# A change to a kernel

A Trainium2 kernel in Tile for eight cores. Each change is traced through the code before it is run; then its result is given, and at the end why.

## The inputs

From the reference program:

~~~python
D_MODEL = 1024
BATCH = 1
SEQ = 512
DEPTH = 1
CHUNK = 64
Q_BLOCK = 128
PLE_DIM = 256
D_MIX = D_MODEL
D_ATTN = D_MIX // 2
D_CONV = D_MIX - D_ATTN
N_HEADS_A = 4
HEAD_DIM_V = D_ATTN // N_HEADS_A
HEAD_DIM_QK = HEAD_DIM_V // 2
CONV_WIDTH = 3
N_IN_PARTS = 8
D_IN = 4 * D_ATTN + 4 * D_CONV
EPS = 1e-6
SUBLN_EPS = 1e-5
DEPTH_2 = 2
N_A_LAYERS = DEPTH_2 // 2
N_B_LAYERS = DEPTH_2 - N_A_LAYERS
CHUNK_2 = 128
A_WIDTH = 2 * D_MODEL
A_GROUPS = 8
A_GROUP_CH = A_WIDTH // A_GROUPS
HEAD_DIM = 64
N_Q_HEADS = D_MODEL // HEAD_DIM
N_KV_HEADS = 4
Q_PER_KV = N_Q_HEADS // N_KV_HEADS
B_WIDTH = N_Q_HEADS * HEAD_DIM
KV_WIDTH = N_KV_HEADS * HEAD_DIM
WINDOW = 128
BLOCK = 128
_drawn_inputs = setup_float32
def setup_float32(seed=0):
    out = dict(first_inputs(seed))
    for name, value in second_inputs(seed + 1).items():
        if name != "x":
            out[name + "_2"] = value
    return out
def setup_float32(seed=0):
    import zlib
    import numpy as np
    out = dict(_drawn_inputs(seed))
    spreads = {}
    factors = {'lambda_k1': 2.773,
     'lambda_q2': 2.922,
     'subln_gain': 13.305,
     'post_norm_gain': 8.912,
     'ple_norm_gain': 17.183,
     'a_ln_g_2': 17.826,
     'a_ln_b_2': 42.163,
     'a_b_s_2': 4.994,
     'a_pre_g_2': 2.682,
     'a_post_g_2': 4.545,
     'kv_norm_g_2': 3.906,
     'b_sinks_2': 30.096,
     'b_pre_g_2': 4.098,
     'b_post_g_2': 17.644}
    for name, (base, spread) in spreads.items():
        noise = np.random.default_rng([zlib.crc32(name.encode()), seed]).standard_normal(out[name].shape)
        drawn = base * np.exp(spread * noise) if base else spread * noise
        out[name] = __import__('jax').numpy.asarray(drawn.astype(out[name].dtype))
    for name, factor in factors.items():
        out[name] = (out[name] * factor).astype(out[name].dtype)
    return out
def setup_inputs():
    return {k: jnp.asarray(v).astype(jnp.bfloat16) for k, v in setup_float32(0).items()}
~~~

## The kernel

This version passes the check below. Parts that the changes do not touch are left out, as marked.

~~~python
# ... lines 1 to 6 stand in the diff
F32 = mybir.dt.float32
AF = mybir.ActivationFunctionType
OP = mybir.AluOpType
AX = mybir.AxisListType
NEG = -1.0e30
ALL = ("core_a", "core_b", "hbm")
def input_shard_spec():
    return {
        "conv_w": (None, None, ALL),
        "a_w_s_2": (None, ALL, None, None),
        "a_b_s_2": (None, ALL, None),
# ... lines 18 to 24 stand in the diff
             gv="h8", vall="h8", kall="b8", vn="v2", pw="v2", hxb="c8", x1b="c8", h2="c8", kl="sg", vl="zs", h3r="f8b",
             gu0="f0", gu1="f1", th0="f2", th1="f4", su0="f5", su1="f7b", zt0="f3", zt1="f7")
def _tables():
    bf = ml_dtypes.bfloat16
    t = np.arange(128)[:, None]
    s = np.arange(128)[None, :]
# ... lines 31 to 38 left out
    hi = np.zeros((128, 8, 192), np.float32)
# ... lines 40 to 54 left out
def kernel(tc, ins, outs):
    nc = tc.nc
    V, S, G, T, SY = nc.vector, nc.scalar, nc.gpsimd, nc.tensor, nc.sync
    out = outs[0]
    RG = [list(range(8))]
    pid = nc.partition_id()
# ... lines 61 to 67 left out
    ET = mybir.EngineType
    def bc_in(ap, n):
        return ap.unsqueeze(2).to_broadcast([ap.shape[0], ap.shape[1], n])
    def bc_mid(ap, n):
        return ap.unsqueeze(1).to_broadcast([ap.shape[0], n, ap.shape[1]])
    pair = np.tile(np.eye(64, dtype=np.float32), (2, 2))
    pair_d = nc.inline_tensor(pair, name="tab_pair")
    with tc.manual_schedule(engines={ET.PE, ET.Activation, ET.DVE, ET.Pool, ET.SP}), tc.sbuf_pool(name="w", bufs=1) as wp, tc.sbuf_pool(name="a", bufs=1) as ap_, \
            tc.sbuf_pool(name="r", bufs=2) as rp, tc.psum_pool(name="ps", bufs=8) as pp:
        def ps(dt=F32, name="bank"):
            return pp.tile([128, 512 if dt == F32 else 1024], dt, name=name, tag="b")
        def at(shape, dt, name, tag=None):
            return ap_.tile(shape, dt, name=name, tag=tag or SHARE.get(name, name))
        xt = at([128, 4, 1024], BF, "xt")
        xd = ins["x"][0].rearrange("(t p) d -> p t d", p=128)
        ident = at([128, 128], BF, "ident")
# ... lines 84 to 88 left out
        S.dma_start(out=ident[:], in_=eye_d[:, :])
        S.dma_start(out=gr1[0:8, :], in_=ins["pre_norm_gain"][0].rearrange("(k p) -> k p", p=128))
        S.dma_start(out=gr1[8:11, 64:128], in_=ins["conv_w"][0])
# ... lines 92 to 94 left out
        def wdma(out, in_, after=None, lim=3):
            d = SY.dma_start(out=out, in_=in_)
            for t in ([after] if after is not None else []) + ([sent[-lim]] if len(sent) >= lim else []):
                tc.add_manual_dep(d.ins, t.ins.name, SYNC, reason="weight pacing")
            sent.append(d)
        def wload(name, shape, src, n=1, tag=None, dst=None, after=None, lim=3, lo=0, hi=None):
            w = dst if dst is not None else wp.tile(shape, BF, name=name, tag=tag or name)
            step = shape[1] // n
            for i in range(lo, n if hi is None else hi):
                wdma(w[:, i * step:(i + 1) * step, :], src[:, i * step:(i + 1) * step, :], after=after if i == lo else None, lim=lim)
            return w
# ... lines 106 to 110 left out
        qa = at([66, 512], HF, "qa")
        ka = at([66, 512], HF, "ka")
# ... lines 113 to 119 left out
        SY.dma_start(out=wA[:, :, 384:512],
                     in_=wid[:, bass.ds((pid // 2) * 128 + 1024, 128)].rearrange("(k p) c -> p k c", p=128))
        SY.dma_start(out=corr[:], in_=corr_d[bass.ds(pid, 1), :, :].rearrange("o p s -> (o p) s"))
        SY.dma_start(out=ka[64:66, :], in_=alibi_d[bass.ds(pid, 1), :, :].rearrange("o p s -> (o p) s"))
        for col, base in ((4, 2048), (5, 3584)):
            wa_col(col, base)
        SY.dma_start(out=xo[:], in_=ins["x"][0][bass.ds(pid * 64, 64), :])
        SY.dma_start(out=po[:], in_=ins["p"][0, 0][bass.ds(pid * 64, 64), :])
        w1 = wp.tile([128, 8, 1024], BF, name="w1", tag="w1")
        w_oa = w1[:, 0:4, :]
        w_ple = w1[:, 4:6, :]
        wload("w_za", [128, 8, 512], wid[:, 1536:2048].rearrange("(k p) c -> p k c", p=128), 2, dst=w_za)
        wload("w_ple", [128, 2, 1024], ins["w_ple_proj"][0].rearrange("(k p) c -> p k c", p=128), dst=w_ple)
        wod = ins["w_out"][0]
        w_oc = wp.tile([128, 8, 1024], BF, name="w_oc", tag="w2")
        for i in range(2):
# ... lines 136 to 147 stand in the diff
        lamr = at([128, 4, 64], BF, "lamr")
        for i, nm in enumerate(["lambda_q1", "lambda_q2", "lambda_k1", "lambda_k2"]):
            G.dma_start(out=lamr[:, i, :], in_=ins[nm][0:1, :].to_broadcast([128, 64]))
        for i, nm in enumerate(["post_norm_gain", "ple_norm_gain", "a_pre_g_2", "a_post_g_2", None, "b_pre_g_2"]):
            src = ins["kv_norm_g_2"][:] if nm is None else ins[nm][0]
            G.dma_start(out=gr[8 * i:8 * (i + 1), :], in_=src.rearrange("(k p) -> k p", p=128))
        G.dma_start(out=gr[64:65, :], in_=ins["subln_gain"][0:1, :])
        G.dma_start(out=gr[65:67, :], in_=ins["a_ln_g_2"][0].rearrange("(k p) -> k p", p=128))
        G.dma_start(out=gr[67:69, :], in_=ins["a_ln_b_2"][0].rearrange("(k p) -> k p", p=128))
        idh = at([128, 128], HF, "idh")
        ones = at([128, 128], BF, "ones")
        V.memset(ones[:], 1.0)
        zer = at([128, 512], BF, "zer")
        V.memset(zer[:], 0.0)
        eps6 = at([128, 1], F32, "eps6")
# ... lines 163 to 174 stand in the diff
                T.matmul(b[:, 0:w], zer[:, 0:128], zer[:, 0:w], start=True, stop=True, skip_group_check=True)
        warm(9)
        gp = ps(BF)
        T.transpose(gp[:, 0:128], gr1[:], ident[:])
        gains1 = at([128, 11], F32, "gains1")
        V.tensor_copy(gains1[:], gp[:, 0:11])
        g_pre = gains1[:, 0:8]
        cw = gains1[:, 8:11]
# ... lines 183 to 234 stand in the diff
            for k in range(8):
                T.matmul(b[:, 0:512], wA[:, k, col * 128:(col + 1) * 128], hT[:, k, :], start=(k == 0), stop=(k == 7))
            return b
        def mmT(w, rhs_list, ncol=8, off=0, bank=None):
            b = bank if bank is not None else ps()
            for c in range(ncol):
                for i, (k, r) in enumerate(rhs_list):
                    T.matmul(b[:, c * 64:(c + 1) * 64], w[:, k, off + c * 128:off + (c + 1) * 128], r, start=(i == 0), stop=(i == len(rhs_list) - 1))
            return b
        def k3(b, n=8):
# ... lines 245 to 265 stand in the diff
            cv = at([128, 512], F32, "cv")
            G.tensor_scalar(cv[64:128, :], gsb[64:128, 0:512], cw[64:128, 0:1], None, OP.mult)
            cv1 = at([128, 512], F32, "cvb")
            G.tensor_scalar(cv1[64:128, :], gsb[64:128, 1:513], cw[64:128, 1:2], None, OP.mult)
            G.tensor_tensor(cv[64:128, :], cv[64:128, :], cv1[64:128, :], OP.add)
            IO = [3, 2, 1, 0]
# ... lines 272 to 275 left out
            for i in IO:
                n = (i + 1) * 128
                sbk[i] = ps()
                T.matmul(sbk[i][:, 0:n], qa[:, i * 128:n], ka[:, 0:n], start=True, stop=False)
                T.matmul(sbk[i][:, i * 128:n], ident[:], corr[:], start=False, stop=True)
            b3 = proj(2)
            zb = mmT(w_za, [(k, hxb[:, k, :]) for k in range(8)], ncol=4)
            for i in IO:
                n = (i + 1) * 128
                V.tensor_reduce(ngm[:, i:i + 1], sbk[i][:, 0:n], AX.X, OP.max, negate=True)
            for i in IO:
                n = (i + 1) * 128
# ... lines 288 to 296 stand in the diff
                V.tensor_scalar(pr[i][:], pr[i][:], den[:, i:i + 1], None, OP.mult)
                if i == 1:
                    V.scalar_tensor_tensor(cv[64:128, :], gsb[64:128, 2:514], cw[64:128, 2:3], cv[64:128, :], OP.mult, OP.add)
            cvb = at([128, 512], F32, "cvb")
            G.tensor_tensor(cvb[64:128, :], cv[64:128, :], bh[64:128, :], OP.mult)
            oT = ps()
            warm(4, oT)
            pt = {}
            for i in IO:
                tbs[i] = ps(HF)
                for j in range(i + 1):
                    T.transpose(tbs[i][:, j * 128:(j + 1) * 128], pr[i][:, j * 128:(j + 1) * 128], idh[:])
            zt = at([128, 512], F32, "zt")
            m1c = at([128, 8, 64], BF, "m1c")
            for i in IO:
                n = (i + 1) * 128
                pt[i] = at([128, n], HF, "pt%d" % i)
                if i in (2,):
                    S.copy(pt[i][:], tbs[i][:, 0:n])
                else:
# ... lines 317 to 323 stand in the diff
            n1 = cc.remote_dma_broadcast_einops(rcc[64:128], m1c[64:128], remote_sem=cc.sems[0], rearrange="R p S f -> S p R f")
            n2 = cc.remote_dma_broadcast_einops(rca[:], m1a[:], remote_sem=cc.sems[1], rearrange="R p S f -> S p R f")
# ... lines 326 to 331 stand in the diff
        for k in range(2):
            T.transpose(tp[:, 512 + k * 64:512 + (k + 1) * 64], po[:, k * 128:(k + 1) * 128], ident[0:64, 0:64])
        for k in range(8):
            T.transpose(tp[:, k * 64:(k + 1) * 64], xo[:, k * 128:(k + 1) * 128], ident[0:64, 0:64])
        gains = at([128, 72], F32, "gains")
        V.tensor_copy(gains[:], gp[:, 0:72])
        g_post, g_ple, g_apre, g_apost, g_kv, g_bpre = [gains[:, 8 * i:8 * i + 8] for i in range(6)]
        pT = at([128, 2, 64], BF, "pT")
        V.tensor_copy(fl(pT[:]), tp[:, 512:640])
        eb = mmT(w_ple, [(k, pT[:, k, :]) for k in range(2)])
# ... lines 342 to 358 left out
        x0 = at([128, 8, 64], F32, "x0")
        def rstd2(banks, scale, name):
            b = ps()
            for i, src in enumerate(banks):
                sq = rp.tile([128, 4, 64], BF, name="sq", tag="sq")
# ... lines 364 to 368 left out
            S.activation(r[:], r[:], AF.Exp, scale=-0.5)
            return r
        def open2():
            bs = [ps(), ps()]
            for b in bs:
                T.matmul(b[:, 0:256], zer[:, 0:128], zer[:, 0:256], start=True, stop=False, skip_group_check=True)
            return bs
        def acc2(bs, w, ks, last, kb=0, p0=0, p1=128):
            for h in range(2):
                for c in range(4):
                    for i, (k, r) in enumerate(ks):
# ... lines 380 to 387 stand in the diff
        rv = rca[:].rearrange("p (h m) f -> p h m f", m=2)
        dd = at([128, 4, 64], F32, "dd")
        i_dd = V.scalar_tensor_tensor(dd[:], rv[:, :, 1, :], neglam[:], rv[:, :, 0, :], OP.mult, OP.add)
        dsq = at([128, 4, 64], BF, "dsq")
        S.activation(dsq[:], dd[:], AF.Square)
        sb = ps()
        T.matmul(sb[:, 0:256], ones[:], fl(dsq[:]), start=True, stop=True)
        V.scalar_tensor_tensor(dd[:], dd[:], g_sub[:], zs[:], OP.mult, OP.mult)
        rd = at([128, 4, 64], F32, "rd")
        S.activation(fl(rd[:]), sb[:, 0:256], AF.Ln, bias=eps5[:], scale=1.0 / 128)
        S.activation(rd[:], rd[:], AF.Exp, scale=-0.5)
        at_b = at([128, 4, 64], HF, "at_b")
        V.tensor_tensor(at_b[:], dd[:], rd[:], OP.mult)
        e_sb = at([128, 8, 64], F32, "e_sb")
# ... lines 402 to 420 stand in the diff
        def norm_res(banks, g, res, rname, tname, oname):
            t = at([128, 8, 64], F32, tname)
            o = at([128, 8, 64], F32, oname)
            r = rstd2([v3(b) for b in banks], 1.0 / 1024, rname)
# ... lines 425 to 457 stand in the diff
        h2 = at([128, 8, 64], BF, "h2")
        h2a = at([128, 8, 8, 64], BF, "h2a")
        for h in range(2):
            V.tensor_tensor(h2[:, H[h], :], t2[:, H[h], :], bc_mid(r2[:], 4), OP.mult)
        S.preload_act_table_set("gelu_apprx_tanh_and_others")
        with tc.collective(replica_groups=RG, shared_outs=[h2a[:]], sems=2) as cc:
            ns = [cc.remote_dma_broadcast_einops(h2a[:, :, H[h], :], h2[:, H[h], :], remote_sem=cc.sems[h], repeat="R p k f -> S p R k f") for h in range(2)]
# ... lines 465 to 470 stand in the diff
        tp = ps(BF)
        T.transpose(tp[:, 0:128], wm[:], ident[:])
        V.tensor_copy(wst[:], tp[:, 0:128])
        rb = ps()
        T.matmul(rb[:, 0:128], ones[:], wst[:], start=True, stop=True)
        hbs = at([128, 128], F32, "hbs")
        V.tensor_scalar(hbs[:], bs_bc[:], 0.5, None, OP.mult)
# ... lines 478 to 484 stand in the diff
        vbk = [ps() for _ in range(4)]
        for h in range(2):
            for n in range(4):
                for k in range(4 * h, 4 * h + 4):
                    for j in range(2):
                        T.matmul(vbk[n][64 * j:64 * j + 64, 0:256], h2a[:, 2 * n + j, k, :], w_a[:, k, 0:256], start=(k == 0), stop=(k == 7))
        with tc.collective(replica_groups=RG, shared_outs=[sta[:]], sems=1) as cc:
            for n in range(4):
                S.activation(gv[:, n, :], vbk[n][:, 0:256], AF.Gelu_apprx_tanh, accum_out=st[:, 0, n:n + 1])
                junk = rp.tile([128, 1024], BF, name="junk", tag="junk")
                V.scalar_tensor_tensor(junk[:, 0:256], gv[:, n, :], 1.0, gv[:, n, :], OP.mult, OP.mult, accum_out=st[:, 1, n:n + 1])
# ... lines 496 to 505 stand in the diff
            wdma(w_b[:, :, i * 256:(i + 1) * 256], wbd[:, :, i * 256:(i + 1) * 256], after=after)
        for i in range(2):
            wb_in(i)
        def uzmm(off, h0=0, h1=8):
            b = ps()
            for k in range(8):
                T.matmul(b[:, 0:(h1 - h0) * 64].rearrange("p (r f) -> p r f", f=64), w_a[:, k, off:off + 128], h2a[:, h0:h1, k, :], start=(k == 0), stop=(k == 7))
            return b
        ya = at([128, 2, 8, 64], BF, "ya")
        yb = at([128, 2, 512], BF, "yb")
        with tc.collective(replica_groups=RG, shared_outs=[ya[:]], sems=2) as cc:
# ... lines 517 to 531 left out
            zt0 = at([128, 512], F32, "zt0")
# ... lines 533 to 541 left out
            zt1 = at([128, 512], F32, "zt1")
            HC = [slice(0, 256), slice(256, 512)]
# ... lines 544 to 546 left out
            G.tensor_tensor(zt1[:, HC[0]], zt1[:, HC[0]], gu1[:, HC[0]], OP.mult)
            s1 = []
            sbs = []
            for c in range(2):
                sb = ps()
                sbs.append(sb)
                for n in range(4):
                    T.matmul(sb[:, n * 128:(n + 1) * 128], vn[:, n, c * 128:(c + 1) * 128], wst[:], start=True, stop=True)
            z1b = uzmm(640, 4, 8)
            for c in range(2):
                s1.append(at([128, 512], F32, "su%d" % c))
# ... lines 558 to 569 stand in the diff
            g4 = cc.last_trigger
# ... lines 571 to 577 stand in the diff
            for wi, w in enumerate((w_ao0, w_ao1)):
                ks = [(k % 8, ya[:, c, k // 2, :]) for k in range(8 * wi, 8 * wi + 8) if k % 2 == c]
                i_ao = acc2(aob, w, ks, c == 1 and wi == 1)
        wb_in(2, after=g4)
        for i in range(3, 8):
# ... lines 583 to 586 left out
        SY.dma_start(out=bias_hi[:], in_=hi_d[:, :, :])
        SY.dma_start(out=bias_lo[:], in_=lo_d[:, :, :])
        SY.dma_start(out=startm[:], in_=start_d[bass.ds(pid, 1), :].to_broadcast([128, 192]))
# ... lines 590 to 598 left out
        SY.dma_start(out=pairm[:], in_=pair_d[:, :])
        kall = at([128, 10, 256], BF, "kall")
        vall = at([64, 10, 256], BF, "vall")
        G.memset(kall[:, 0:2, :], 0.0)
        G.memset(vall[:, 0:2, :], 0.0)
        t3, h3, r3 = norm_res(aob, g_apost, x2, "r3", "t3", "h3")
        hkb = at([128, 8, 64], BF, "hkb")
        hbb = at([128, 8, 64], BF, "hbb")
        for h in range(2):
            V.tensor_tensor(t3[:, H[h], :], t3[:, H[h], :], bc_mid(r3[:], 4), OP.mult)
            V.tensor_tensor(h3[:, H[h], :], t3[:, H[h], :], x2[:, H[h], :], OP.add)
            V.tensor_tensor(hkb[:, H[h], :], h3[:, H[h], :], bc_in(g_kv[:, H[h]], 64), OP.mult)
            G.tensor_tensor(hbb[:, H[h], :], h3[:, H[h], :], bc_in(g_bpre[:, H[h]], 64), OP.mult)
        sq4 = at([128, 8, 64], BF, "sq4")
# ... lines 613 to 619 stand in the diff
                    T.matmul(kb[64 * j:64 * j + 64, g * 64:(g + 1) * 64], w_kv[:, k, g * 64:(g + 1) * 64], hkb[:, k, :], start=(k == 0), stop=(k == 7))
        rb4 = ps()
        for k in range(8):
            T.matmul(rb4[:, 0:64], ones[:], sq4[:, k, :], start=(k == 0), stop=(k == 7))
        for k in range(8):
            T.matmul(rb4[0:64, 64:65], sq4[:, k, :], ones[:, 0:1], start=(k == 0), stop=(k == 7))
        vb2 = ps()
        for k in range(8):
            T.matmul(vb2[0:64, 0:256], hkb[:, k, :], w_kv[:, k, 256:512], start=(k == 0), stop=(k == 7))
        r4 = at([128, 65], F32, "r4")
        S.activation(r4[:, 0:64], rb4[:, 0:64], AF.Ln, bias=eps6[:], scale=1.0 / 1024)
# ... lines 631 to 636 left out
        with tc.collective(replica_groups=RG, shared_outs=[kall[:, 2:10, :], vall[:, 2:10, :]], sems=2) as cc:
            V.tensor_tensor(ksd[:].rearrange("p (g r) -> p g r", g=4), kb[:, 0:256].rearrange("p (g r) -> p g r", g=4), bc_mid(r4[:, 0:64], 4), OP.mult)
            S.activation(vsd[:], vb2[0:64, 0:256], AF.Copy, scale=r4[0:64, 64:65])
            n1 = cc.remote_dma_broadcast_einops(kall[:, 2:10, :], ksd[:], remote_sem=cc.sems[0], repeat="R p f -> S p R f")
            n2 = cc.remote_dma_broadcast_einops(vall[:, 2:10, :], vsd[:], remote_sem=cc.sems[1], repeat="R p f -> S p R f")
            g5 = cc.last_trigger
            cc.wait_inc(cc.sems[0], n1, acquire=[kall[:, 2:10, :]])
            cc.wait_inc(cc.sems[1], n2, acquire=[vall[:, 2:10, :]])
# ... lines 645 to 649 left out
        for tau in range(8):
            V.tensor_tensor(bhi[:, tau, :], bias_hi[:, tau, :], startm[:], OP.add)
        sinkf = at([128, 8], F32, "sinkf")
        V.tensor_copy(sinkf[:], sinkb[:])
        qT = at([128, 8, 64], BF, "qT")
        V.tensor_tensor(qT[:], k3(qb), bc_mid(r4q[:], 8), OP.mult)
        banks = {}
        for gp_ in range(2):
            for j in range(2):
                b = ps()
                banks[j, gp_] = b
                for gi in range(2):
                    g = 2 * gp_ + gi
# ... lines 663 to 682 stand in the diff
        pw = at([128, 8, 192], BF, "pw")
        ptw = at([64, 8, 3, 128], BF, "ptw")
        def pv(t, gp_, j):
            return t[:].rearrange("p (g j) -> p g j", j=2)[:, 2 * gp_:2 * gp_ + 2, j:j + 1].rearrange("p g j -> p (g j)")
        order = [(0, 0), (0, 1), (1, 0), (1, 1)]
        nsink = at([128, 8], F32, "nsink")
        V.tensor_scalar(nsink[:], sinkf[:], -1.0, None, OP.mult)
        for gp_, j in order:
            b = banks[j, gp_]
            lo = 64 * j
            for gi in range(2):
# ... lines 694 to 755 stand in the diff
        V.scalar_tensor_tensor(fl(y2[:]), ob[:], 0.5, fl(zsl[:]), OP.mult, OP.mult)
        fb = ps()
        warm(4, fb)
        for k in range(8):
            for j in range(2):
                T.matmul(fb[64 * j:64 * j + 64, :], y2[:, k, :], w_bo[:, k, 512 * j:512 * j + 512], start=(k == 0), stop=(k == 7))
        junk = rp.tile([128, 1024], BF, name="junk", tag="junk")
        ss5 = at([128, 1], F32, "ss5")
        S.activation(junk[:, 0:512], fb[:], AF.Square, accum_out=ss5[:])
        tf = at([128, 512], F32, "tf")
        V.tensor_tensor(tf[:], fb[:], gbrow[:], OP.mult)
        pb = ps()
        T.matmul(pb[:, 0:1], pairm[:], ss5[:], start=True, stop=True)
        r5 = at([128, 1], F32, "r5")
        S.activation(r5[:], pb[:, 0:1], AF.Ln, bias=eps6[:], scale=1.0 / 1024)
# ... lines 771 to 780 stand in the diff
~~~

## The check

Each version is built for the chip and then run in the instruction-level simulator with its race detector on. The run must end, and the outputs must be finite and agree with the reference within bounds. A version can fail by a data race, a semaphore race, a deadlock, NaN or inf, wrong values, a read of memory that it has not written, or a refusal by the build. The simulator fills memory that was never written with NaN and refuses most reads of bytes that still belong to an earlier tile. Tile gives a tile its slot at its first write; tiles of one tag take their slots in the order in which the code first writes them, while other ready work may be reordered; a deadlock over slots is found when the kernel is built.

## Change 1, to the kernel above

~~~diff
--- before.py
+++ after.py
@@ -1,6 +1,9 @@
+import math
 import numpy as np
 import ml_dtypes
 import concourse.bass as bass
+from concourse.libnrt import PhysicalAddress, logical_to_physical_core_id
+from concourse.replica_groups import get_dma_mask_from_physical
 from concourse import mybir
 BF = mybir.dt.bfloat16
 HF = mybir.dt.float16
@@ -18,7 +21,7 @@
         "a_ln_g_2": (None, ALL),
         "a_ln_b_2": (None, ALL),
     }
-SHARE = dict(csb="f0", cv="f1", bh="f2", thc="f3", zt="f4", cvb="f5", e_sb="f6", x0="f7", x1="f0", thg="f1",
+SHARE = dict(csb="f0", cv="f1", bh="f2", thc="f3", zt="f6", zr1="f7", cvb="f8", e_sb="f6", x0="f7", x1="f0", thg="f1",
              x2="f8", t1="f2", t2="f3", tg="f4", h3="f3", t3="f2", zr="f0", thz="f1", zsl="f4", tf="f5",
              xt="b8", h2a="b8", hT="h8", ptw="h8", gsb="c1", ya="c1", m1a="c2", y2="c2", m1c="c3", h3h="c3",
              vsb="c4", hkb="c4", rca="c5", hbb="c5", rcc="c6", qT="c6", xo="c7", orow="c7", yb="c7",
@@ -136,12 +139,12 @@
             SY.dma_start(out=w_oc[64:128, 4 * i:4 * i + 4, :],
                          in_=wod[512 + 256 * i:768 + 256 * i, :].rearrange("(r p) c -> p r c", p=64))
         wload("w_oa", [128, 4, 1024], wod[0:512, :].rearrange("(k p) c -> p k c", p=128), 2, dst=w_oa)
-        w_g = wload("w_g", [128, 8, 1024], ins["w_ple_gate"][0].rearrange("(k p) c -> p k c", p=128), 4)
+        wg_src = ins["w_ple_gate"][0].rearrange("(k p) c -> p k c", p=128)
+        w_g = wload("w_g", [128, 8, 1024], wg_src, 4, hi=2, lim=2)
         waid = ins["a_w_in_2"][0]
         w_a = wp.tile([128, 8, 768], BF, name="w_a")
         def wa_in(j, base, after=None):
             wdma(w_a[:, :, j * 256:(j + 1) * 256], waid[:, bass.ds(pid * 256 + base, 256)].rearrange("(k p) c -> p k c", p=128), after=after)
-        wa_in(0, 2048)
         ws = at([128, 128], BF, "ws")
         bs_bc = at([128, 128], BF, "bs_bc")
         G.memset(gr[:], 0.0)
@@ -163,12 +166,16 @@
         V.memset(eps6[:], 1e-6)
         eps5 = at([128, 1], F32, "eps5")
         V.memset(eps5[:], 1e-5)
+        ln8 = at([128, 1], F32, "ln8")
+        V.memset(ln8[:], math.log(8.0))
         nhalf = at([128, 4], F32, "nhalf")
         V.memset(nhalf[:], -0.5)
         gsb = at([128, 514], BF, "gsb")
         V.memset(gsb[64:128, 0:2], 0.0)
         V.memset(qa[64:66, :], 1.0)
         V.tensor_copy(idh[:], ident[:])
+        identf = at([128, 128], F32, "identf")
+        V.tensor_copy(identf[:], ident[:])
         def warm(n, bank=None, w=512):
             b = bank if bank is not None else ps()
             for _ in range(n):
@@ -183,52 +190,26 @@
         hT = at([128, 8, 512], HF, "hT")
         ssx = at([128, 4], F32, "ssx")
         rsx = at([128, 4], F32, "rsx")
-        xn = [at([128, 1024], HF, "xn%d" % t, "f%d" % (3 + t)) for t in range(4)]
+        onesf = at([128, 128], F32, "onesf")
+        V.memset(onesf[:], 1.0)
+        dg = at([128, 4, 128], F32, "dg", "f3")
         def sq_x(t):
             junk = rp.tile([128, 1024], BF, name="junk", tag="junk")
-            if t == 2:
-                V.scalar_tensor_tensor(junk[:], xt[:, t, :], 1.0, xt[:, t, :], OP.mult, OP.mult, accum_out=ssx[:, t:t + 1])
-            else:
-                S.activation(junk[:], xt[:, t, :], AF.Square, accum_out=ssx[:, t:t + 1])
+            S.activation(junk[:], xt[:, t, :], AF.Square, accum_out=ssx[:, t:t + 1])
         def rs_x(t):
             S.activation(rsx[:, t:t + 1], ssx[:, t:t + 1], AF.Ln, bias=eps6[:], scale=1.0 / 1024)
             S.activation(rsx[:, t:t + 1], rsx[:, t:t + 1], AF.Exp, scale=-0.5)
-        def xn_x(t):
-            V.tensor_scalar(xn[t][:], xt[:, t, :], rsx[:, t:t + 1], None, OP.mult)
         def tr_x(t):
-            tp = ps(HF)
+            tp = ps(BF)
             for k in range(8):
-                T.transpose(tp[:, k * 128:(k + 1) * 128], xn[t][:, k * 128:(k + 1) * 128], idh[:])
-            return tp
-        def ev_x(t, tp):
-            if t == 3:
-                for k in range(8):
-                    S.activation(hT[:, k, t * 128:(t + 1) * 128], tp[:, k * 128:(k + 1) * 128], AF.Copy, scale=g_pre[:, k:k + 1])
-            else:
-                V.tensor_tensor(hT[:, :, t * 128:(t + 1) * 128], tp[:].rearrange("p (k r) -> p k r", k=8), bc_in(g_pre, 128), OP.mult)
-        sq_x(0)
-        rs_x(0)
-        sq_x(1)
-        rs_x(1)
-        xn_x(0)
-        tp0 = tr_x(0)
-        warm(1)
-        xn_x(1)
-        tp1 = tr_x(1)
-        warm(4)
-        sq_x(2)
-        ev_x(0, tp0)
-        sq_x(3)
-        rs_x(2)
-        rs_x(3)
-        xn_x(2)
-        tp2 = tr_x(2)
-        xn_x(3)
-        tp3 = tr_x(3)
-        warm(2)
-        ev_x(1, tp1)
-        ev_x(2, tp2)
-        ev_x(3, tp3)
+                T.transpose(tp[:, k * 128:(k + 1) * 128], xt[:, t, k * 128:(k + 1) * 128], ident[:])
+            V.tensor_tensor(hT[:, :, t * 128:(t + 1) * 128], tp[:].rearrange("p (k r) -> p k r", k=8), bc_in(g_pre, 128), OP.mult)
+        for t in range(4):
+            tr_x(t)
+            warm((3, 2, 2, 3)[t])
+            sq_x(t)
+            rs_x(t)
+            G.tensor_scalar(dg[:, t, :], identf[:], rsx[:, t:t + 1], None, OP.mult)
         S.preload_act_table_set("exp_and_others")
         def proj(col):
             b = ps()
@@ -245,21 +226,29 @@
             return b[:, 0:n * 64].rearrange("p (k r) -> p k r", k=n)
         def fl(t):
             return t.rearrange("p k r -> p (k r)")
+        b1 = proj(0)
+        rbp = ps()
+        for t in range(4):
+            T.matmul(rbp[:, t * 128:(t + 1) * 128], onesf[:], dg[:, t, :], start=True, stop=True)
+        rb_ = at([128, 512], F32, "rb_", "f4")
+        S.copy(rb_[:], rbp[:])
+        r2b = at([128, 512], F32, "r2b", "f5")
+        S.activation(r2b[64:128, :], rbp[64:128, :], AF.Square)
+        V.scalar_tensor_tensor(qa[0:64, :], b1[0:64, :], 0.125, rb_[0:64, :], OP.mult, OP.mult)
+        csb = at([128, 512], F32, "csb")
+        V.tensor_tensor(csb[64:128, :], b1[64:128, :], r2b[64:128, :], OP.mult)
+        b2 = proj(1)
+        V.tensor_tensor(ka[0:64, :], b2[0:64, :], rb_[0:64, :], OP.mult)
+        V.tensor_tensor(gsb[64:128, 2:514], b2[64:128, :], csb[64:128, :], OP.mult)
         hxb = at([128, 8, 64], HF, "hxb")
-        V.tensor_copy(hxb[:], hT[:, :, bass.ds(pid * 64, 64)])
-        b1 = proj(0)
-        S.activation(qa[0:64, :], b1[0:64, :], AF.Copy, scale=0.125)
-        csb = at([128, 512], F32, "csb")
-        S.copy(csb[64:128, :], b1[64:128, :])
-        b2 = proj(1)
-        V.tensor_copy(ka[0:64, :], b2[0:64, :])
-        V.tensor_tensor(gsb[64:128, 2:514], b2[64:128, :], csb[64:128, :], OP.mult)
+        V.tensor_tensor(hxb[:], hT[:, :, bass.ds(pid * 64, 64)], rb_[:, bass.ds(pid * 64, 64)].unsqueeze(1).to_broadcast([128, 8, 64]), OP.mult)
         vb = ps()
         for t in range(4):
             for k in range(8):
                 T.matmul(vb[:, t * 128:(t + 1) * 128], hT[:, k, t * 128:(t + 1) * 128], wA[:, k, 384:512], start=(k == 0), stop=(k == 7))
         vsb = at([128, 4, 128], HF, "vsb")
-        S.copy(vsb[:].rearrange("p t d -> p (t d)"), vb[:])
+        for t in range(4):
+            S.activation(vsb[:, t, :], vb[:, t * 128:(t + 1) * 128], AF.Copy, scale=rsx[:, t:t + 1])
         rca = at([128, 8, 64], HF, "rca")
         rcc = at([128, 8, 64], BF, "rcc")
         with tc.collective(replica_groups=RG, shared_outs=[rca[:], rcc[64:128]], sems=2) as cc:
@@ -288,9 +277,12 @@
                 pr[i] = at([128, n], HF, "pr%d" % i)
                 S.activation(pr[i][:], sbk[i][:, 0:n], AF.Exp, bias=ngm[:, i:i + 1], accum_out=den[:, i:i + 1])
             thc = at([128, 512], F32, "thc")
-            S.activation(thc[64:128, :], b3[64:128, :], AF.Tanh, scale=0.5)
+            zr1 = at([128, 512], F32, "zr1")
+            V.tensor_tensor(zr1[64:128, :], b3[64:128, :], rb_[64:128, :], OP.mult)
+            S.activation(thc[64:128, :], zr1[64:128, :], AF.Tanh, scale=0.5)
             bh = at([128, 512], F32, "bh")
             S.activation(bh[64:128, :], b3[0:64, :], AF.Copy, scale=0.5)
+            G.tensor_tensor(bh[64:128, :], bh[64:128, :], rb_[64:128, :], OP.mult)
             tbs = {}
             for i in IO:
                 V.reciprocal(den[:, i:i + 1], den[:, i:i + 1])
@@ -317,7 +309,7 @@
                     V.tensor_copy(pt[i][:], tbs[i][:, 0:n])
                 for j in range(i + 1):
                     T.matmul(oT[:, i * 128:n], vsb[:, j, :], pt[i][:, j * 128:(j + 1) * 128], start=(j == 0), stop=(j == i))
-            V.scalar_tensor_tensor(zt[64:128, :], thc[64:128, :], 1.0, b3[64:128, :], OP.add, OP.mult)
+            V.scalar_tensor_tensor(zt[64:128, :], thc[64:128, :], 1.0, zr1[64:128, :], OP.add, OP.mult)
             V.tensor_tensor(m1c[64:128].rearrange("p s f -> p (s f)"), cvb[64:128, :], zt[64:128, :], OP.mult)
             m1a = at([128, 8, 64], HF, "m1a")
             S.copy(m1a[:].rearrange("p s f -> p (s f)"), oT[:])
@@ -326,6 +318,7 @@
             g1 = cc.last_trigger
             cc.wait_inc(cc.sems[0], n1, acquire=[rcc[64:128]])
             cc.wait_inc(cc.sems[1], n2, acquire=[rca[:]])
+        wload("w_g", [128, 8, 1024], wg_src, 4, dst=w_g, lo=2, after=g1)
         gp = ps(BF)
         T.transpose(gp[:, 0:128], gr[:], ident[:])
         tp = ps(BF)
@@ -380,8 +373,11 @@
                         m = T.matmul(bs[h][:, c * 64:(c + 1) * 64], w[p0:p1, k, (4 * h + c) * 128:(4 * h + c + 1) * 128], r,
                                      start=False, stop=(last and i == len(ks) - 1), skip_group_check=True)
             return m
+        S.copy(fl(x0[:]), tp[:, 0:512])
+        x0h = at([128, 8, 64], HF, "x0h", "c8")
+        V.tensor_copy(fl(x0h[:]), tp[:, 0:512])
         mixb = [ps(), ps()]
-        warm(5, mixb[0])
+        warm(3, mixb[0])
         for b in mixb:
             T.matmul(b[:, 0:256], zer[:, 0:128], zer[:, 0:256], start=True, stop=False, skip_group_check=True)
         acc2(mixb, w_oc, [(r, rcc[64:128, r, :]) for r in range(8)], False, p0=64)
@@ -402,19 +398,19 @@
         V.scalar_tensor_tensor(e_sb[:], k3(eb), 0.5, bc_in(g_ple, 64), OP.mult, OP.mult)
         sqe = at([128, 8, 64], BF, "sq4")
         S.activation(sqe[:], k3(eb), AF.Square)
-        S.copy(fl(x0[:]), tp[:, 0:512])
-        warm(4, sb)
+        g0 = mmT(w_g, [(k, x0h[:, k, :]) for k in range(8)])
         acc2(mixb, w_oa, [(k, at_b[:, k, :]) for k in range(4)], True)
         re_b = ps()
         for k in range(8):
             T.matmul(re_b[:, 0:64], ones[:], sqe[:, k, :], start=(k == 0), stop=(k == 7))
-        wa_in(1, 0, after=g1)
+        wa_in(0, 2048)
+        wa_in(1, 0)
         wa_in(2, 4096)
         SY.dma_start(out=ws[:], in_=ins["a_w_s_2"][0, 0])
         SY.dma_start(out=bs_bc[:], in_=ins["a_b_s_2"][0].to_broadcast([128, 128]))
         wao_d = ins["a_w_out_2"][0].rearrange("(k p) c -> p k c", p=128)
         w_ao0 = wload("w_ao0", [128, 8, 1024], wao_d[:, 0:8, :], 4, tag="w0")
-        w_ao1 = wload("w_ao1", [128, 8, 1024], wao_d[:, 8:16, :], 4, tag="w1", hi=2)
+        w_ao1 = wload("w_ao1", [128, 8, 1024], wao_d[:, 8:16, :], 4, tag="w1", hi=0)
         H = [slice(0, 4), slice(4, 8)]
         def v3(b):
             return b[:, 0:256].rearrange("p (k r) -> p k r", k=4)
@@ -425,33 +421,47 @@
             for h in range(2):
                 V.tensor_tensor(t[:, H[h], :], v3(banks[h]), bc_in(g[:, H[h]], 64), OP.mult)
             return t, o, r
-        t1, x1, r1 = norm_res(mixb, g_post, x0, "r1", "t1", "x1")
+        t1 = at([128, 8, 64], HF, "t1", "c3")
+        x1 = at([128, 8, 64], F32, "x1")
+        g_post8 = at([128, 8], F32, "g_post8")
+        V.tensor_scalar(g_post8[:], g_post, 0.125, None, OP.mult)
+        gb = [ps(), ps()]
+        for b in gb:
+            T.matmul(b[:, 0:256], zer[:, 0:128], zer[:, 0:256], start=True, stop=False, skip_group_check=True)
+        sq1 = [rp.tile([128, 4, 64], BF, name="sq", tag="sq") for _ in range(2)]
+        for h in range(2):
+            V.tensor_tensor(t1[:, H[h], :], v3(mixb[h]), bc_in(g_post8[:, H[h]], 64), OP.mult)
+            S.activation(sq1[h][:], v3(mixb[h]), AF.Square)
+        acc2(gb, w_g, [(k, t1[:, k, :]) for k in range(4)], False)
+        rb1 = ps()
+        for h in range(2):
+            for k in range(4):
+                T.matmul(rb1[:, 0:64], ones[:], sq1[h][:, k, :], start=(h == 0 and k == 0), stop=(h == 1 and k == 3))
+        acc2(gb, w_g, [(k, t1[:, k, :]) for k in range(4, 8)], True)
+        r1 = at([128, 64], F32, "r1")
+        S.activation(r1[:], rb1[:, 0:64], AF.Ln, bias=eps6[:], scale=1.0 / 1024)
+        S.activation(r1[:], r1[:], AF.Exp, scale=-0.5, bias=ln8[:])
         r_e = at([128, 64], F32, "r_e")
         S.activation(r_e[:], re_b[:, 0:64], AF.Ln, bias=eps6[:], scale=1.0 / 1024)
         S.activation(r_e[:], r_e[:], AF.Exp, scale=-0.5)
+        S.preload_act_table_set("exp_and_others")
+        V.tensor_tensor(x1[:], t1[:], bc_mid(r1[:], 8), OP.mult)
+        V.tensor_tensor(x1[:], x1[:], x0[:], OP.add)
         G.tensor_tensor(e_sb[:], e_sb[:], bc_mid(r_e[:], 8), OP.mult)
-        S.preload_act_table_set("exp_and_others")
-        x1b = at([128, 8, 64], HF, "x1b")
-        gb = [ps(), ps()]
-        warm(5, gb[0])
-        for b in gb:
-            T.matmul(b[:, 0:256], zer[:, 0:128], zer[:, 0:256], start=True, stop=False, skip_group_check=True)
-        for h in range(2):
-            V.tensor_tensor(t1[:, H[h], :], t1[:, H[h], :], bc_mid(r1[:], 4), OP.mult)
-            V.tensor_tensor(x1b[:, H[h], :], t1[:, H[h], :], x0[:, H[h], :], OP.add)
-            acc2(gb, w_g, [(k, x1b[:, k, :]) for k in range(4 * h, 4 * h + 4)], h == 1)
-        G.tensor_tensor(x1[:], t1[:], x0[:], OP.add)
+        lg = at([128, 8, 64], F32, "lg", "f2")
         thg = at([128, 8, 64], F32, "thg")
         x2 = at([128, 8, 64], F32, "x2")
         tg = at([128, 8, 64], F32, "tg")
+        warm(3)
         for h in range(2):
-            S.activation(thg[:, H[h], :], v3(gb[h]), AF.Tanh, scale=0.5)
+            V.tensor_tensor(lg[:, H[h], :], v3(gb[h]), bc_mid(r1[:], 4), OP.mult)
+            V.tensor_tensor(lg[:, H[h], :], lg[:, H[h], :], k3(g0)[:, H[h], :], OP.add)
+            S.activation(thg[:, H[h], :], lg[:, H[h], :], AF.Tanh, scale=0.5)
         S.preload_act_table_set("natural_log_exp_and_others")
         t2 = at([128, 8, 64], F32, "t2")
         for h in range(2):
             V.scalar_tensor_tensor(tg[:, H[h], :], thg[:, H[h], :], 1.0, e_sb[:, H[h], :], OP.add, OP.mult)
             V.tensor_tensor(x2[:, H[h], :], tg[:, H[h], :], x1[:, H[h], :], OP.add)
-        warm(3)
         r2 = rstd2([x2[:, H[0], :], x2[:, H[1], :]], 1.0 / 1024, "r2")
         for h in range(2):
             V.tensor_tensor(t2[:, H[h], :], x2[:, H[h], :], bc_in(g_apre[:, H[h]], 64), OP.mult)
@@ -465,6 +475,7 @@
             g2 = cc.last_trigger
             for h in range(2):
                 cc.wait_inc(cc.sems[h], ns[h], acquire=[h2a[:, :, H[h], :]])
+        wload("w_ao1", [128, 8, 1024], wao_d[:, 8:16, :], 4, dst=w_ao1, after=g2)
         wst = at([128, 128], BF, "wst")
         wm = at([128, 128], BF, "wm")
         G.affine_select(out=wm[:], in_=ws[:], compare_op=OP.is_ge, fill=0.0, base=0, pattern=[[-1, 128]], channel_multiplier=1)
@@ -478,7 +489,7 @@
         add = at([128, 2, 128], F32, "add")
         for c in range(2):
             V.scalar_tensor_tensor(add[:, c, :], rb[:, 0:128], hln[:, 2 + c:3 + c], hbs[:], OP.mult, OP.add)
-        warm(14)
+        warm(9)
         gv = at([128, 4, 256], F32, "gv")
         st = at([128, 2, 4], F32, "st")
         sta = at([128, 8, 8], F32, "sta")
@@ -496,10 +507,9 @@
             n1 = cc.remote_dma_broadcast_einops(sta[:], st[:].rearrange("p a n -> p (a n)"), remote_sem=cc.sems[0], repeat="R p f -> S p R f")
             g3 = cc.last_trigger
             cc.wait_inc(cc.sems[0], n1, acquire=[sta[:]])
-        wload("w_ao1", [128, 8, 1024], wao_d[:, 8:16, :], 4, dst=w_ao1, lo=2, after=g3)
         w_kv = wp.tile([128, 8, 512], BF, name="w_kv")
         for c, nm in enumerate(("w_k_2", "w_v_2")):
-            wdma(w_kv[:, :, 256 * c:256 * c + 256], ins[nm].rearrange("(k p) c -> p k c", p=128))
+            wdma(w_kv[:, :, 256 * c:256 * c + 256], ins[nm].rearrange("(k p) c -> p k c", p=128), after=g3 if c == 0 else None)
         w_b = wp.tile([128, 8, 2048], BF, name="w_b")
         wbd = ins["b_w_in_2"][0].rearrange("(k p) c -> p k c", p=128)
         def wb_in(i, after=None):
@@ -558,12 +568,12 @@
                 V.scalar_tensor_tensor(s1[c][:].rearrange("p (n t) -> p n t", n=4), sbs[c][:].rearrange("p (n t) -> p n t", n=4), hln[:, c:c + 1],
                                        bc_mid(add[:, c, :], 4), OP.mult, OP.add)
                 if c == 0:
-                    V.tensor_tensor(yb[:, 0, :], s1[0][:], zt0[:], OP.mult)
+                    G.tensor_tensor(yb[:, 0, :], s1[0][:], zt0[:], OP.mult)
             n0 = cc.remote_dma_broadcast_einops(ya[:, 0], yb[:, 0, :].rearrange("p (s f) -> p s f", f=64), remote_sem=cc.sems[0], rearrange="R p S f -> S p R f")
-            V.tensor_tensor(yb[:, 1, HC[0]], s1[1][:, HC[0]], zt1[:, HC[0]], OP.mult)
             S.activation(th1[:, HC[1]], z1b[:, 0:256], AF.Tanh, scale=0.5)
             S.preload_act_table_set("natural_log_exp_and_others")
             V.scalar_tensor_tensor(zt1[:, HC[1]], th1[:, HC[1]], 1.0, z1b[:, 0:256], OP.add, OP.mult)
+            V.tensor_tensor(yb[:, 1, HC[0]], s1[1][:, HC[0]], zt1[:, HC[0]], OP.mult)
             V.tensor_tensor(zt1[:, HC[1]], zt1[:, HC[1]], gu1[:, HC[1]], OP.mult)
             V.tensor_tensor(yb[:, 1, HC[1]], s1[1][:, HC[1]], zt1[:, HC[1]], OP.mult)
             n1 = cc.remote_dma_broadcast_einops(ya[:, 1], yb[:, 1, :].rearrange("p (s f) -> p s f", f=64), remote_sem=cc.sems[1], rearrange="R p S f -> S p R f")
@@ -571,7 +581,7 @@
             cc.wait_inc(cc.sems[0], n0, acquire=[ya[:, 0]])
             cc.wait_inc(cc.sems[1], n1, acquire=[ya[:, 1]])
         aob = [ps(), ps()]
-        warm(5, aob[0])
+        warm(10, aob[0])
         for b in aob:
             T.matmul(b[:, 0:256], zer[:, 0:128], zer[:, 0:256], start=True, stop=False, skip_group_check=True)
         for c in range(2):
@@ -613,7 +623,7 @@
         for h in range(2):
             S.activation(sq4[:, H[h], :], h3[:, H[h], :], AF.Square)
         kb = ps()
-        warm(6, kb)
+        warm(8, kb)
         for g in range(4):
             for k in range(8):
                 for j in range(2):
@@ -663,20 +673,12 @@
                     o = b[:, gi * 192:(gi + 1) * 192]
                     T.matmul(o, ident[:], bhi[:, 2 * g + j, :], start=(gi == 0), stop=False, skip_group_check=True)
                     T.matmul(o, ident[:], bias_lo[:, 2 * g + j, :], start=False, stop=False, skip_group_check=True)
-        zbk = mmT(w_b, [(k, hbb[:, k, :]) for k in range(8)], off=1024)
-        zr = at([128, 8, 64], F32, "zr")
-        V.tensor_tensor(zr[:], k3(zbk), bc_mid(r4[:, 0:64], 8), OP.mult)
-        thz = at([128, 8, 64], F32, "thz")
-        S.activation(thz[:], zr[:], AF.Tanh, scale=0.5)
         h3h = at([128, 8, 64], HF, "h3h")
         S.copy(h3h[:], h3[:])
         kl = at([128, 3, 256], BF, "kl")
         vl = at([64, 3, 256], BF, "vl")
         V.tensor_copy(kl[:], kall[:, bass.ds(pid, 3), :])
         i_vl = V.tensor_copy(vl[:], vall[:, bass.ds(pid, 3), :])
-        zsl = at([128, 8, 64], F32, "zsl")
-        G.tensor_tensor(zsl[:], thz[:], zr[:], OP.mult)
-        G.tensor_tensor(zsl[:], zsl[:], zr[:], OP.add)
         mx = at([128, 8], F32, "mx")
         es = at([128, 8], F32, "es")
         den2 = at([128, 8], F32, "den2")
@@ -694,62 +696,73 @@
                 g = 2 * gp_ + gi
                 T.matmul(b[:, gi * 192:(gi + 1) * 192].rearrange("p (s f) -> p s f", s=3), fl(qT[lo:lo + 64, 2 * g:2 * g + 2, :]),
                          kl[lo:lo + 64, :, g * 64:(g + 1) * 64], start=False, stop=True, skip_group_check=True)
-        def s_max(gp_, j):
-            b = banks[j, gp_]
-            V.tensor_reduce(pv(mx, gp_, j), b[:, 0:384].rearrange("p (g s) -> p g s", g=2), AX.X, OP.max, negate=True)
-            V.tensor_tensor(pv(mx, gp_, j), pv(mx, gp_, j), pv(nsink, gp_, j), OP.min)
-            V.tensor_tensor(pv(es, gp_, j), pv(sinkf, gp_, j), pv(mx, gp_, j), OP.add)
-            for gi in range(2):
-                tau = 2 * (2 * gp_ + gi) + j
-                S.activation(pw[:, tau, :], b[:, gi * 192:(gi + 1) * 192], AF.Exp, bias=mx[:, tau:tau + 1], accum_out=den2[:, tau:tau + 1])
-            S.activation(pv(es, gp_, j), pv(es, gp_, j), AF.Exp)
         ob = ps()
         tb3 = ps(HF)
         for k in range(8):
             T.transpose(tb3[64 * (k // 4):64 * (k // 4) + 64, (k % 4) * 128:(k % 4 + 1) * 128], h3h[:, k, :], idh[:])
-        warm(8, ob)
+        zbk = mmT(w_b, [(k, hbb[:, k, :]) for k in range(8)], off=1024)
+        warm(6, ob)
+        def s_max(gp_):
+            sl = slice(4 * gp_, 4 * gp_ + 4)
+            for j in range(2):
+                V.tensor_reduce(pv(mx, gp_, j), banks[j, gp_][:, 0:384].rearrange("p (g s) -> p g s", g=2), AX.X, OP.max, negate=True)
+            V.tensor_tensor(mx[:, sl], mx[:, sl], nsink[:, sl], OP.min)
+            V.tensor_tensor(es[:, sl], sinkf[:, sl], mx[:, sl], OP.add)
+        def s_exp(gp_):
+            sl = slice(4 * gp_, 4 * gp_ + 4)
+            for tau in range(4 * gp_, 4 * gp_ + 4):
+                S.activation(pw[:, tau, :], banks[tau % 2, gp_][:, (tau // 2 % 2) * 192:(tau // 2 % 2 + 1) * 192], AF.Exp, bias=mx[:, tau:tau + 1], accum_out=den2[:, tau:tau + 1])
+                if tau == 4 * gp_:
+                    S.activation(es[:, sl], es[:, sl], AF.Exp)
         tbk = {}
-        def s_norm(gp_, j):
-            V.tensor_tensor(pv(den2, gp_, j), pv(den2, gp_, j), pv(es, gp_, j), OP.add)
-            V.reciprocal(pv(den2, gp_, j), pv(den2, gp_, j))
+        def s_norm(pair_):
+            sl = slice(2 * pair_, 2 * pair_ + 2)
+            V.tensor_tensor(den2[:, sl], den2[:, sl], es[:, sl], OP.add)
+            V.reciprocal(den2[:, sl], den2[:, sl])
             tb = ps(BF)
-            for gi in range(2):
-                tau = 2 * (2 * gp_ + gi) + j
-                V.tensor_scalar(pw[:, tau, :], pw[:, tau, :], den2[:, tau:tau + 1], None, OP.mult)
+            for i in range(2):
+                tau = 2 * pair_ + i
+                (V if i == 0 else G).tensor_scalar(pw[:, tau, :], pw[:, tau, :], den2[:, tau:tau + 1], None, OP.mult)
                 for s_ in range(3):
-                    T.transpose(tb[0:64, (gi * 3 + s_) * 128:(gi * 3 + s_ + 1) * 128], pw[:, tau, s_ * 64:(s_ + 1) * 64], ident[:])
-            tbk[gp_, j] = tb
+                    T.transpose(tb[0:64, (i * 3 + s_) * 128:(i * 3 + s_ + 1) * 128], pw[:, tau, s_ * 64:(s_ + 1) * 64], ident[:])
+            tbk[pair_] = tb
             warm(2, ob)
-        def s_copy(n):
-            gp_, j = order[n]
-            tb = tbk[gp_, j]
-            for gi in range(2):
-                tau = 2 * (2 * gp_ + gi) + j
-                src = tb[0:64, gi * 384:(gi + 1) * 384]
-                dst = ptw[:, tau].rearrange("p s q -> p (s q)")
-                if n == 3 and gi == 1:
-                    S.copy(dst, src)
-                else:
-                    V.tensor_copy(dst, src)
-        s_max(*order[0])
-        s_max(*order[1])
-        s_norm(*order[0])
-        s_max(*order[2])
-        s_norm(*order[1])
-        s_copy(0)
-        s_max(*order[3])
+        def s_copy(pair_, act):
+            src = tbk[pair_][0:64, 0:768]
+            dst = ptw[:, 2 * pair_:2 * pair_ + 2].rearrange("p a s q -> p (a s q)")
+            if act == 2:
+                V.tensor_copy(dst[:, 0:384], src[:, 0:384])
+                S.copy(dst[:, 384:768], src[:, 384:768])
+            elif act:
+                S.copy(dst, src)
+            else:
+                V.tensor_copy(dst, src)
+        s_max(0)
+        s_exp(0)
+        s_max(1)
+        s_exp(1)
+        zr = at([128, 8, 64], F32, "zr")
+        V.tensor_tensor(zr[:], k3(zbk), bc_mid(r4[:, 0:64], 8), OP.mult)
+        thz = at([128, 8, 64], F32, "thz")
+        S.activation(thz[:], zr[:], AF.Tanh, scale=0.5)
         S.preload_act_table_set("natural_log_exp_and_others")
-        s_norm(*order[2])
-        s_copy(1)
-        s_norm(*order[3])
-        s_copy(2)
-        s_copy(3)
-        for n, (gp_, j) in enumerate(order):
-            for gi in range(2):
-                g = 2 * gp_ + gi
-                tau = 2 * g + j
-                for s_ in range(3):
-                    T.matmul(ob[64 * j:64 * j + 64, g * 128:(g + 1) * 128], vl[:, s_, g * 64:(g + 1) * 64], ptw[:, tau, s_, :], start=(s_ == 0), stop=(s_ == 2))
+        s_norm(0)
+        s_norm(1)
+        s_copy(0, 0)
+        s_norm(2)
+        s_copy(1, 0)
+        s_norm(3)
+        zsl = at([128, 8, 64], F32, "zsl")
+        G.tensor_tensor(zsl[:], thz[:], zr[:], OP.mult)
+        G.tensor_tensor(zsl[:], zsl[:], zr[:], OP.add)
+        s_copy(2, 1)
+        s_copy(3, 2)
+        for tau in range(8):
+            g, j = tau // 2, tau % 2
+            for s_ in range(3):
+                T.matmul(ob[64 * j:64 * j + 64, g * 128:(g + 1) * 128], vl[:, s_, g * 64:(g + 1) * 64], ptw[:, tau, s_, :], start=(s_ == 0), stop=(s_ == 2))
+        oall = wp.tile([128, 7, 512], BF, name="oall", tag="w0")
+        G.memset(oall[:], 0.0)
         h3r = at([128, 512], F32, "h3r")
         S.copy(h3r[:], tb3[:, 0:512])
         y2 = at([128, 8, 64], BF, "y2")
@@ -771,10 +784,20 @@
         S.activation(r5[:], r5[:], AF.Exp, scale=-0.5)
         orow = at([128, 512], BF, "orow")
         V.scalar_tensor_tensor(orow[:], tf[:], r5[:], h3r[:], OP.mult, OP.add)
-        oall = wp.tile([128, 8, 512], BF, name="oall", tag="w0")
         with tc.collective(replica_groups=RG, shared_outs=[oall[:]], sems=1) as cc:
-            n1 = cc.remote_dma_broadcast_einops(oall[:], orow[:], remote_sem=cc.sems[0], repeat="R p f -> S p R f")
-            cc.wait_inc(cc.sems[0], n1, acquire=[oall[:]])
+            for arm in tc.SwitchCoreId([ET.Pool], n=512):
+                rank = arm.logical % 8
+                dst = logical_to_physical_core_id(arm.logical - rank, arm.node_id_4)
+                if rank == 0:
+                    cc.wait_entry_barrier(synchronizes=[oall[:]])
+                    total = sum(bin(get_dma_mask_from_physical(logical_to_physical_core_id(arm.logical + r, arm.node_id_4), dst)).count("1") for r in range(1, 8))
+                    cc.wait_inc(cc.sems[0], total, acquire=[oall[:]])
+                else:
+                    to = PhysicalAddress.from_phys(dst, node_id=arm.node_id_4)
+                    cc.remote_dma(oall[:, rank - 1, :], orow[:], remote_sem=cc.sems[0], pid=to.pnc, routing_id=to.rid,
+                                  dma_engine_mask=get_dma_mask_from_physical(arm.pa.phys, dst))
         ov = out[0].rearrange("(r p) d -> p r d", p=64)
-        SY.dma_start(out=ov[:, :, 0:512], in_=oall[0:64])
-        S.dma_start(out=ov[:, :, 512:1024], in_=oall[64:128])
+        for j, q in enumerate((SY, S)):
+            q.dma_start(out=ov[:, 0, 512 * j:512 * j + 512], in_=orow[64 * j:64 * j + 64, :])
+        for j, q in enumerate((SY, S)):
+            q.dma_start(out=ov[:, 1:8, 512 * j:512 * j + 512], in_=oall[64 * j:64 * j + 64])
~~~

### Trace

1. Hunks in order.
   - Imports: `math`, `PhysicalAddress`, DMA-mask helpers.
   - `SHARE`: `zt` to f6, `zr1` on f7, `cvb` to f8.
   - `w_g` split in halves; `wa_in(0, …)` moved later.
   - New `ln8`, `identf`, `onesf`, and `dg` on f3.
   - Front norm: `hT` holds un-normalised x times gain; `rb_` (f4), `r2b` (f5) and `rsx` apply the row scale after the projections, but for `hxb`, which `rb_` scales before its projection.
   - `zr1` and a Pool multiply on `bh`.
   - `x0` moved up, `x0h` (c8), `g0` bank; `w_ao1` loaded after `g2`.
   - Post-norm: `t1` (c3, fp16), `g_post8`, `gb`, `rb1`, `lg` (f2).
   - Warm counts, `w_kv` pacing, Pool `yb`.
   - Attention: `s_max`, `s_exp`, `s_norm`, `s_copy` regrouped; `zbk` and `zsl` moved.
   - End: `oall` of 7 rows on w0, memset, gather to rank 0.

2. Row scale. Is `rb_` the right broadcast? `T.matmul(rbp[:, t * 128:(t + 1) * 128], onesf[:], dg[:, t, :], start=True, stop=True)` gives, at column s, the sum over k of `identf[k,s]*rsx[k,t]`, which is `rsx[s,t]` on all 128 partitions. For t=0, 1 and 3 the columns are 0–127, 128–255 and 384–511: 2048 bytes, one bank. Each start clears bits only, and each group is one matmul, so earlier columns keep their data. fp32 operands match on both sides.

3. Its consumers. `qa` takes 0.125·b1·r and `ka` takes b2·r. `csb` takes b1·r² and `gsb` takes b2·csb, so the product of two projections has r². `vsb[:, t, :]` scales by `rsx[:, t:t + 1]`, where the partition is the token inside chunk t. `hxb` multiplies the same 64-token window from `hT` and `rb_`. `b3` feeds `zr1` (rows 64–127) and `bh`, each multiplied by `rb_`, and the old `b3[64:128, :]` in `zt` is replaced by `zr1`. All the printed projections are covered, with rows 64–127 of b1 taking r² for the product with b2. Each VectorE instruction has at most one PSUM tensor, which the Trainium skill's PSUM page requires (a second would read as zeros).

4. Pool operands. `dg`, `bh`, `yb`, the odd `pw` tiles and `oall` are all SBUF; `identf`, `rsx`, `rb_`, `s1`, `zt0` and `den2` are SBUF too. No Pool instruction in the diff names a bank.

5. Tags.
   - f3: `dg`, `thc`, `t2`, `zt0`, `h3`.
   - f4: `rb_`, `tg`, `th1`, `zsl`. The last printed read of `rb_` is the Pool `bh` multiply, well before `tg`.
   - f5: `r2b`, `su0`, `tf`.
   - f6: `zt`, `e_sb`; `zt` is last read by the `m1c` product.
   - f7: `zr1`, `x0`, `zt1`.
   - f8: `cv1`, `cvb`, `x2`.
   - c8: `hxb`, `x0h`, `h2`; `zb` is issued long before `x0h`, and `g0` long before `h2`.

   No successor is written ahead of a read its own release needs.

6. `t1` on c3 follows `m1c`, the source of a remote send. Can it overwrite bytes still being sent? The send is an access of `m1c[64:128]` that Tile records, and the slot's release follows all accessors. `t1` also needs `mixb`, hence the data received in `rcc`. The wait is extra delay with no path back to the send.

7. Weights. First `w_g` load: n=4, step 2, i=0 and 1, so k 0–3; the second, `lo=2`, writes k 4–7 behind `g1`. Both precede `g0` in the code, and the reads are tracked. `w_ao1` with `hi=0` runs no trip, so takes no slot; the later load has all four trips, k 0–7, after `g2`. Its w1 predecessor is last read by `acc2(mixb, w_oa, …)`, which does not depend on this load. `wa_in(0, 2048)` now runs before the `vbk` reads of columns 0–255.

8. Post-norm. `t1 = mix*g/8`; `r1 = exp(-0.5·ln(mean+eps) + ln 8)` is eight times the rsqrt. So `t1*r1` is the full norm, and `x1` adds `x0`. The gate is linear: `g0` is w_g on `x0h`, and `gb*r1` is w_g on the normed part. `lg` sums them before the tanh with 0.5. fp16 range is protected by the 1/8. `sq1` takes the two sq buffers; both are released by `rb1` before `rstd2`.

9. Banks there. Live at `rb1`: `mixb` 2, `sb`, `g0`, `re_b`, `gb` 2, `rb1` = 8. `warm(3)` wants another: `sb` was last read by the `rd` Ln on ScalarE, issued earlier, and `mixb` by `sq1` and `t1`. Neither waits for that warm. No cycle follows from the printed lines.

10. Attention. tau=5: gp_=1, j=1, `tau // 2 % 2`=0, columns 0–191 of `banks[1,1]`, the same block the score matmul wrote. tau=0 and tau=7 give `banks[0,0]` columns 0–191 and `banks[1,1]` columns 192–383. `pv` maps j to alternate columns of 4·gp_..+3, so the slice covers both j. The sign holds: `mx` is the negated max, minimum with `-sink`, and `es = sink + mx`. `s_norm(pair_)` needs `den2` of both taus, written by `s_exp`.

11. Bank count: four score banks, `ob`, `tb3`, `zbk` = 7, first `tb` = 8. The second `tb` needs a free one; score banks end with `s_exp(0)` and `s_exp(1)`, both ahead of it and independent of `tb`. `tb` holds 768 bf16 columns, 1536 bytes. `ptw` for pair 3 gets taus 6 and 7 in the same (i, s, q) order; act 2 splits at 384, one tau each. `ob` groups finish one by one; the next start cannot harm completed data.

12. Final gather. Ranks 1–7 write `oall[:, rank - 1, :]`, slots 0–6, and rank 0 stores its `orow` to r=0 and `oall` to r=1–7. Does a send race the memset on rank 0? `shared_outs` names all of `oall`, and the memset precedes the collective. The wait total sums set mask bits for r=1 to 7, one +1 per participating engine. That agrees with the Trainium skill's account that each participating engine posts a +1 on its last descriptor; how `cc.remote_dma` counts is inside the library and not printed.

13. On ranks 1–7, `oall` stays zero in r=1–7, and r=0 gets the local row. Their `out` is finite but incomplete. `G.memset(oall[:], 0.0)` keeps those ranks from reading bytes of w0 that still belong to an earlier tile. Whether the comparison reads every core's `out` is not stated; the memset covers exactly the reads on those ranks. This remains the one open risk of wrong values.

14. Space: `identf` and `onesf` add 512 bytes each and the small columns tens more, while `oall` shrinks inside w0. The total cannot be formed from the printed lines.

15. Forecast: the algebra, tags and banks close. The riskiest new access is the remote write into rank 0's `oall`, with the memset and `shared_outs=[oall[:]]` before it and `cc.wait_inc(cc.sems[0], total, acquire=[oall[:]])` after it. A pass is expected, with the incomplete output of ranks 1–7 as the main doubt.

Verdict before the run: it passes the check (chance of passing: 72 in 100).

### Result

The version passed the check.

## Why change 1 passed

A near version read memory that it had not written, or went out of bounds:

~~~text
concourse.bass_interp.WorkerFailure: Worker process crashed during simulation: 1 (exit code 1), 2 (exit code 1), 3 (exit code 1), 4 (exit code 1), 5 (exit code 1), 6 (exit code 1), 7 (exit code 1), 8 (exit code 1)
Worker 1 raised RuntimeError: Attempt to read data for sbuf tensor w_g_154 (id: 18) accessed memory that's uninitialized
(The other workers' errors are in this exception's `raised`, and on stderr.)
~~~

From that version to this one:

~~~diff
--- before.py
+++ after.py
@@ -319,4 +319,5 @@
             cc.wait_inc(cc.sems[0], n1, acquire=[rcc[64:128]])
             cc.wait_inc(cc.sems[1], n2, acquire=[rca[:]])
+        wload("w_g", [128, 8, 1024], wg_src, 4, dst=w_g, lo=2, after=g1)
         gp = ps(BF)
         T.transpose(gp[:, 0:128], gr[:], ident[:])
@@ -403,5 +404,4 @@
         for k in range(8):
             T.matmul(re_b[:, 0:64], ones[:], sqe[:, k, :], start=(k == 0), stop=(k == 7))
-        wload("w_g", [128, 8, 1024], wg_src, 4, dst=w_g, lo=2, after=g1)
         wa_in(0, 2048)
         wa_in(1, 0)
~~~

The place most easily broken is the split load of `w_g`. The first call, with `hi=2`, writes only k 0–3. The new product `g0 = mmT(w_g, [(k, x0h[:, k, :]) for k in range(8)])` reads k 0–7, and it now stands earlier than any gate matmul did before.

Tile orders a read only behind writes that the code has already traced. So the second half must be written in the code before `g0`. The line that does this is `wload("w_g", [128, 8, 1024], wg_src, 4, dst=w_g, lo=2, after=g1)`, printed just after the `cc.wait_inc` lines of the mixing collective.

In the near version the same call stood after the `re_b` matmuls, below `g0`. Then k 4–7 had no earlier write for `g0` to wait on, and the simulator stopped with "Attempt to read data for sbuf tensor w_g_154 (id: 18) accessed memory that's uninitialized". The message names the tensor and not the reader. Of the printed reads of `w_g` it can only be `g0`, since the two `acc2(gb, w_g, …)` calls come after both positions of the call.

At the end, rank 0's reads of `oall` wait for the count that `cc.wait_inc(cc.sems[0], total, acquire=[oall[:]])` announces. The call itself holds no engine.

The trace in hindsight. The forecast was right. Step 7 decided it: it gave k 0–3 and k 4–7 and put both loads before `g0`, the order that the near version broke. Step 15 nevertheless named `oall` as the riskiest access.

Step 9 is false in "= 8": its own list, `mixb` 2, `sb`, `g0`, `re_b`, `gb` 2, `rb1`, is 2+1+1+1+2+1 = 8, yet step 9 itself says `sb` was last read by the earlier `rd` Ln and `mixb` by `sq1` and `t1`, all above `rb1` in the code, so at `rb1` only five still have reads to come: `g0`, `re_b`, `gb` 2 and `rb1`. Its conclusion that no cycle follows stands.

Step 12 left the unit of `remote_dma` counts to the library, and step 13 left open whether every core's `out` is compared. The pass settles both for the simulator; a chip run is not run.

To carry over. When a weight load is split and a new matmul reads the whole tile earlier than before, check that every part's load stands above that first read in the code, because Tile makes a read wait only for writes already traced.
